# A change to a kernel

A Trainium2 kernel in raw Bass. Each change is traced through the code before it is run; then its result is given, and at the end why.

## The inputs

From the reference program:

~~~python
D_MODEL = 1024
BATCH = 1
SEQ = 256
DEPTH = 1
RWKV_HEADS = 8
RWKV_HD = 64
RWKV_W = RWKV_HEADS * RWKV_HD
DECAY_LORA = 64
ICLR_LORA = 64
VRES_LORA = 32
GATE_LORA = 128
LNX_EPS = 64e-5
SB_HEADS = 8
SB_HD = 64
SB_W = SB_HEADS * SB_HD
SB_BLOCK = 128
MEM_LEN = 256
MEM_HEADS = 4
MEM_HD = 128
MEM_W = MEM_HEADS * MEM_HD
N_BRANCH = 3
BRANCH_W = 512
D_FF = 2816
CONV_W = 3
NORM_EPS = 1e-6
RWKV_SPLITS = (RWKV_W, RWKV_W, RWKV_W, DECAY_LORA, ICLR_LORA, GATE_LORA)
RWKV_COLS = sum(RWKV_SPLITS)
IN_COLS = RWKV_COLS + 3 * SB_W + MEM_W + N_BRANCH * D_MODEL
DEPTH_2 = 2
N_A = DEPTH_2 // 2
N_B = DEPTH_2 - N_A
M_HEADS = 4
M_DQK = 128
M_DV = D_MODEL // M_HEADS
M_CHUNK = 64
M_SPLITS = [M_HEADS * M_DQK, 2 * M_HEADS * M_DQK, 2 * M_HEADS * M_DQK + M_HEADS * M_DV,
            2 * M_HEADS * M_DQK + 2 * M_HEADS * M_DV, 2 * M_HEADS * M_DQK + 2 * M_HEADS * M_DV + M_HEADS]
M_IN = 2 * M_HEADS * M_DQK + 2 * M_HEADS * M_DV + 2 * M_HEADS
A_HEADS = 8
MOBA_TOPK = 3
def setup_inputs(seed=0):
    out = dict(first_inputs(seed))
    for name, value in second_inputs(seed + 1).items():
        if name != "x":
            out[name + "_2"] = value
    return out
def setup_inputs(seed=0):
    import zlib
    import numpy as np
    out = dict(_drawn_inputs(seed))
    spreads = {}
    factors = {'decay_w2': 6.812,
     'iclr_a0': 4.123,
     'k_k': 4.18,
     'k_a': 2.86,
     'lnx_g': 3.355,
     'lnx_b': 8.0,
     'sb_q_norm_g': 6.12,
     'sb_k_norm_g': 5.764,
     'mem_norm_g': 8.0,
     'mem_q_norm_g': 8.0,
     'mem_k_norm_g': 8.0,
     'conv_b': 3.658,
     'a_h_norm_2': 5.182,
     'kv_norm_2': 8.0,
     'k_norm_2': 8.0,
     'b_norm_2': 8.0,
     'b_q_norm_2': 8.0,
     'f_conv_b_2': 6.134}
    for name, (base, spread) in spreads.items():
        noise = np.random.default_rng([zlib.crc32(name.encode()), seed]).standard_normal(out[name].shape)
        drawn = base * np.exp(spread * noise) if base else spread * noise
        out[name] = __import__('jax').numpy.asarray(drawn.astype(out[name].dtype))
    for name, factor in factors.items():
        out[name] = (out[name] * factor).astype(out[name].dtype)
    return out
~~~

## The kernel

This version passes the check below. Parts that the changes do not touch are left out, as marked.

~~~python
from contextlib import ExitStack
import concourse.bass as bass
from concourse import mybir
import numpy as np
F32 = mybir.dt.float32
F32R = mybir.dt.float32r
ALU = mybir.AluOpType
ACT = mybir.ActivationFunctionType
AX = mybir.AxisListType
P = 128
T = 256
TT = T // P
D = 1024
KD = D // P
# ... lines 15 to 20 left out
RING = 8
# ... lines 22 to 24 left out
PARAMS = [("n1", 8), ("mg", 8), ("mu", 14), ("w0", 4), ("a0", 4), ("kk", 4), ("ka", 4), ("rk", 4),
          ("lg", 4), ("lb", 4), ("sbq", 1), ("sbk", 1), ("mq", 1), ("mk", 1), ("n2", 8),
          ("an", 8), ("bi", 1), ("bf", 1), ("ah", 8), ("kvn", 8), ("kn", 1), ("bn", 8), ("bq", 1),
          ("f0", 8), ("f1", 8)]
for _f in range(3):
    PARAMS += [(f"cw{_f}", 3 * 2 * KF), (f"cb{_f}", 2 * KF)]
PCOL, _at = {}, 0
for _n, _k in PARAMS:
# ... lines 33 to 40 stand in the diff
for _n, _k in CONSTS + CONSTS2:
    CCOL[_n] = (_at, _k)
    _at += _k
NCON = _at
NCON1 = CCOL[CONSTS2[0][0]][0]
def constants():
# ... lines 47 to 53 left out
    put("ident", np.eye(P))
    put("ones", np.ones((P, P)))
    put("bones", same * 1.0)
    strict, incl = same & (s < t), same & (s <= t)
    put("mask4", np.concatenate([strict * 1.0, incl * 1.0, incl * 1.0, strict * -1.0], 1))
    lev = []
    for m in (1, 2, 4, 8, 16, 32):
        off = (s // (2 * m) == t // (2 * m)) & ((s // m) % 2 == 1) & ((t // m) % 2 == 0)
        lev.append(np.eye(P) - off)
    put("lev", np.concatenate(lev, 1))
    put("rev", (s >= t) * 1.0)
    z = np.zeros((P, P))
    put("negS", np.concatenate([(s >= t) * NEG, z, (s >= t) * NEG], 1))
# ... lines 67 to 71 left out
    cos, sin = np.ones((P, T)), np.zeros((P, T))
# ... lines 73 to 81 left out
    put("scan", np.tile((np.arange(T) % CH != 0) * 1.0, (P, 1)))
# ... lines 83 to 86 left out
    put("one", np.ones((P, T)))
    put("eps", np.tile(np.array([[1e-6, 64e-5]]), (P, 1)))
# ... lines 89 to 91 left out
LIN = ([f"rw{u}" for u in range(7)] + ["sq0", "sq1", "sk0", "sk1", "sv0", "sv1", "mq0", "mq1",
# ... lines 93 to 107 left out
SLOT_END = slot_ends()
# ... lines 109 to 133 left out
def program(nc, ins, out):
    ctx = ExitStack()
    with ctx:
        sems = {}
        def sem(name):
            if name not in sems:
                sems[name] = ctx.enter_context(nc.semaphore(name))
            return sems[name]
# ... lines 142 to 155 left out
        def freed(name):
            return free(name), unit[name][1] // 4 + 1
        KB = 256
        ARENA = 201
        MID = 104.5
        arena = ctx.enter_context(nc.sbuf_tensor("arena", [P, int(MID * KB)], F32))
        arena2 = ctx.enter_context(nc.sbuf_tensor("arena2", [P, int((ARENA - MID) * KB)], F32))
# ... lines 163 to 169 stand in the diff
            at = int(kb * KB) + off
            half = int(MID * KB)
            assert at >= half or at + c * n <= half
            v = arena[:, at:at + c * n] if at < half else arena2[:, at - half:at - half + c * n]
            return v.rearrange("p (c n) -> p c n", c=c) if c > 1 else v
        ring = [view(4 * i, 1, SLOT * P) for i in range(RING)]
        upper = [view(32 + 4 * i, 1, SLOT * P) for i in range(HRING)]
        con1 = view(48, 1, NCON1)
        par = view(57.75, 1, NPAR)
        assert NCON1 <= 9.75 * KB and NPAR <= 2.75 * KB
        small = view(60.5, 1, 128)
        rstd = view(61, 1, T)
        wgate = view(62, KD, 8)
        HH = view(62.5, KD, T)
        HL = view(70.5, KD, T)
        base = 78.5
        ys = view(base, 12, T)
        pb = view(base + 12, 14, T)
        YH = view(base + 12, 12, T)
        T2 = view(base + 12, 4, 512)
        r0 = base + 26
        SG = view(r0, 4, T)
        LC = view(r0 + 4, 4, T)
        AA = view(r0 + 8, 4, T)
        GG = view(r0 + 12, 4, T)
        lora = view(r0 + 12, 1, 1024)
        K1 = view(r0 + 16, 4, T)
        AR = view(r0 + 20, 8, T)
        KM = view(r0 + 28, 4, T)
        BN = view(r0 + 32, 4, T)
# ... lines 200 to 205 stand in the diff
        MM = view(r0 + 4, TT, 512)
        SA = view(r0 + 8, TT, 512)
        z0 = r0 + 40
        z1 = z0 + 16
        mv = view(z0, TT, 512)
        sbv = view(z0 + 4, TT, 512)
        memH = view(z0 + 8, KD, T)
        tok = view(z0, 8, 512)
        sgm = view(z0, 2, T)
        prod = view(z0 + 2, 1, T)
        sbqk = view(z1, 8, T)
        mqk = view(z1 + 8, 8, T)
        zb = view(z1 + 16, 8, 384)
        memT = view(z1 + 16, KD, T)
        mP = view(z1 + 16, 2, 512)
        mPT = view(z1 + 20, 2, 512)
        eb = view(z1 + 28, 8, 384)
        sqs = view(z1 + 16, 8, T)
        sqm = view(z1 + 28, 8, T)
        quad = view(z1, 16, 384)
        MP = view(z1 + 24, 16, P)
        X = view(z1 + 24, 4, 512)
        XT = view(z1 + 32, 4, 512)
        YT = view(z1 + 24, 4, T)
        YQ = view(z1 + 28, 4, T)
        xT = view(z1 + 32, KD, T)
        mg = view(z1, KD, T)
        mgH = view(z1 + 8, KD, T)
        AH = view(r0, KF, T)
        AL = view(r0 + 22, KF, T)
        acc = view(z0 + 4, 2, 512)
# ... lines 237 to 242 stand in the diff
        og = view(base + 16, KD, T)
        rowLF = view(base + 24, 1, T)
        rowF = view(base + 25, 1, T)
        rowG = view(base + 26, 1, T)
        rowM2 = view(base + 27, 1, 2 * T)
        rowT = view(base + 29, 1, T)
# ... lines 249 to 257 left out
        h2L = view(z1 + 8, KD, T)
        ak = view(base + 8, KD, T)
        aq = view(base + 16, KD, T)
        av = view(base + 26, TT, D)
        ao = view(base + 34, KD, T)
        aoH = view(base + 74, KD, T)
        con2 = view(z1 + 24, 1, NCON - NCON1)
        asq = {"q": view(base + 42, KD, T), "k": view(z1, KD, T)}
        atm = {"q": view(base + 50, KD, T), "k": view(z1 + 16, KD, T)}
# ... lines 267 to 269 left out
        def cst(name, rows=P):
            at, k = CCOL[name]
            if at >= NCON1:
                return con2[0:rows, at - NCON1:at - NCON1 + k]
            return con1[0:rows, at:at + k]
        def pcol(name, i=0, rows=P):
            return par[0:rows, PCOL[name] + i:PCOL[name] + i + 1]
        ident, ones, bones = cst("ident"), cst("ones"), cst("bones")
        eps6, epsln = con1[:, CCOL["eps"][0]:CCOL["eps"][0] + 1], con1[:, CCOL["eps"][0] + 1:CCOL["eps"][0] + 2]
        omm = small[:, 0:14]
        PRE = SLOT_END["mv1"] + 3
        UPS = KF
        def fr(ap):
            first = ap.tensor.name == arena.name
            row = int(MID * KB) if first else int((ARENA - MID) * KB)
            part_, at = ap.offset // row, ap.offset % row + (0 if first else int(MID * KB))
            for (a, b), place in zip(places, rounded):
                if a * KB <= at < b * KB:
                    w = int((b - a) * KB)
                    return bass.AP(tensor=place, offset=part_ * w + at - int(a * KB),
                                   ap=[[w, ap.ap[0][1]]] + [list(x) for x in ap.ap[1:]])
            raise AssertionError(at / KB)
        def rd(ap):
            return fr(ap).bitcast(F32)
        def bc(ap, n):
            return ap.unsqueeze(1).to_broadcast([ap.shape[0], n, ap.shape[1]])
        def ready(eng, name, n=1):
            eng.wait_ge(sem(name), n)
        def up_loop(eng, body):
            for j in range(4):
                body(0, j)
            with eng.Fori(1, UPS // 4) as i:
                for j in range(4):
                    body(i, j)
            for j in range(UPS % 4):
                body(UPS // 4, j)
# ... lines 306 to 319 stand in the diff
                    sp.wait_ge(sem("slots_used"), i * RING + (j - RING + 1))
                    slot(i, j)
            ready(sp, "x_final", 4)
            sp.dma_start(out, xT).then_inc(sem("stored"), 16)
            sp.wait_ge(sem("stored"), 16)
        @block.tensor
        def _(pe):
            state = {"slot": 0, "blk": 0, "A": 0, "B": 0, "inc": False}
# ... lines 328 to 333 left out
            def weights(n):
                s, b = state["slot"], state["blk"]
# ... lines 336 to 339 left out
                if state["blk"] == SLOT:
                    state["slot"], state["blk"] = s + 1, 0
                c = slice(b * P, (b + n) * P)
                return fr(upper[s % HRING][:, c]), fr(ring[s % RING][:, c])
# ... lines 344 to 348 left out
            def part(x, *at):
                return fr(x[0][at]), fr(x[1][at])
# ... lines 351 to 359 left out
            def project(names, src, wait=None, nk=KD):
                for n, name in enumerate(names):
                    o = open_(name)
                    for m in range(2):
                        for k in range(nk):
                            w = weights(1)
                            if wait and n == 0 and m == 0:
                                pe.wait_ge(sem(wait), k + 1)
                            last = mm3(o[:, m * T:(m + 1) * T], w, part(src, slice(0, P), k), k == 0, k == nk - 1)
                    close(last, name)
            def project_tok(names, src, wait=None):
                o = [open_(n) for n in names]
                for k in range(KD):
                    w = weights(4)
                    if wait:
                        pe.wait_ge(sem(wait), k + 1)
                    for t in range(TT):
                        last = mm3(o[t][:, :], w, part(src, slice(0, P), k, slice(t * P, (t + 1) * P)),
# ... lines 378 to 386 stand in the diff
            def reduce_pairs(names, lhs, src, s, n0=0):
                for u, name in enumerate(names):
# ... lines 389 to 401 stand in the diff
                    o = open_(f"{name}{u}")
                    ready(pe, "lora_in", need)
                    for m in range(2):
                        c = 2 * u + m
                        last = mm(o[:, m * T:(m + 1) * T], lora[lo:hi, col + c * P:col + (c + 1) * P],
                                  pb[lo:hi, ch, :], True, True)
                    close(last, f"{name}{u}")
            reduce_pairs(["kn0", "kn1"], bones, BN, "kk_sq")
            project(["sk0", "sk1"], H)
            project_tok(["sv0", "sv1"], H)
            project(["mq0", "mq1"], H)
            project(["mk0", "mk1"], M, "h_m")
            project_tok(["mv0", "mv1"], M)
            reduce_pairs(["sqn0", "sqn1", "skn0", "skn1"], bones, sqs, "sb_sq")
            reduce_pairs(["mqn0", "mqn1", "mkn0", "mkn1"], ones, sqm, "mem_sq")
            reduce_pairs(["bon0", "bon1"], bones, BN, "bonus_in")
# ... lines 418 to 425 left out
            for h in range(8):
                o = open_(f"cs{h}")
                ready(pe, "sb_sp", h // 4 + 1)
                mm(o[:, 0:384], cst("rev"), eb[:, h, :], True, False)
                close(mm(o[:, P:T], ones, eb[:, h, T:T + P], False, True), f"cs{h}")
# ... lines 431 to 708 left out
            for h in range(8):
# ... lines 710 to 720 left out
                hs = slice(h * P, (h + 1) * P)
# ... lines 722 to 724 left out
            project([f"bo{u}" for u in range(4)], (aoH, ao))
            ffn(2, "r6")
            assert state["A"] == len(LIN) and state["B"] == len(SM)
            assert state["slot"] == ins["w"].shape[0] and state["blk"] == 0
        @block.scalar
        def _(act):
            own = [0]
            def step(ins_):
                own[0] += 1
                ins_.then_inc(sem("act_step"), 1)
                act.wait_ge(sem("act_step"), own[0])
            def split_one(s, use):
                act.wait_ge(sem(f"w{s % RING}"), use * 16)
                A(fr(upper[s % HRING]), ring[s % RING], ACT.Copy).then_inc(sem("w_upper"), 1)
            def split_to(end):
                while split[0] < min(end, nslots):
                    s = split[0]
                    if s >= HRING:
                        ready(act, "slots_used", s - HRING + 1)
                    split_one(s, s // RING + 1)
                    split[0] += 1
            split, nslots = [0], ins["w"].shape[0]
            def take(name):
                if name in SLOT_END:
                    split_to(SLOT_END[name] + 2)
                act.wait_ge(*full(name))
                return bank(name)
            def upper_of(tag, src, dst, n=KD, w=1):
                for k in range(n):
                    ready(act, f"{tag}_f", k + 1)
                    A(fr(dst[:, k * w:(k + 1) * w, :]), src[:, k * w:(k + 1) * w, :], ACT.Copy)\
                        .then_inc(sem(f"{tag}_upper"), 1)
            def release(ins_, name):
                ins_.then_inc(free(name), 1)
            def A(o, i, f, **kw):
                return nc.scalar.activation(o, i, f, **kw)
            def rms(tag, name, src, sq, sd):
                A(sq, src, ACT.Square).then_inc(sem(f"sq_{tag}"), 1)
                o = take(name)
                release(A(sd, o[:, 0:T], ACT.Sqrt, bias=eps6, scale=1.0 / D), name)
            def inverse_root(names, dst, n, s):
                for u, name in enumerate(names):
                    release(A(dst[:, 2 * u:2 * u + 2, :], take(name)[:, :], ACT.Ln, bias=eps6,
                              scale=1.0 / n), name)
                for u, name in enumerate(names):
# ... lines 770 to 802 stand in the diff
            for name, dst, b in (("dl", SG, "w0"), ("al", AA, "a0")):
                for u in range(2):
                    o = take(f"{name}{u}")
                    for m in range(2):
                        c = 2 * u + m
                        last = A(dst[:, c, :], o[:, m * T:(m + 1) * T], ACT.Sigmoid, bias=pcol(b, c))
                        if m == 0:
                            last.then_inc(sem("act_aux"), 1)
                    release(last, f"{name}{u}")
            copy2("gl0", GT[:, 0:2, :])
            copy2("gl1", GT[:, 2:4, :])
            for u in range(2):
                release(A(KM[:, 2 * u:2 * u + 2, :], take(f"kn{u}")[:, :], ACT.Sqrt), f"kn{u}")
# ... lines 816 to 818 left out
            step(A(GG, LC, ACT.Exp, scale=-DECAY))
            ready(act, "cum_prev")
            A(LC, LC, ACT.Exp, scale=DECAY).then_inc(sem("decays"), 1)
            A(SG, SG, ACT.Exp, scale=-DECAY).then_inc(sem("decays"), 1)
# ... lines 823 to 832 left out
            split_to(PRE)
            for f in range(2):
                hs = slice(4 * f, 4 * f + 4)
                act.wait_ge(*freed(f"z{4 * f + 3}"))
                ready(act, "mem_n", 4)
                step(A(eb[:, hs, :], zb[:, hs, :], ACT.Abs))
                step(A(eb[:, hs, :], eb[:, hs, :], ACT.Exp, scale=-1.0))
                A(eb[:, hs, :], eb[:, hs, :], ACT.Ln, bias=1.0).then_inc(sem("sb_ln"), 1)
# ... lines 841 to 843 left out
            for c in range(4):
                o = take(f"so{c}")
                A(ys[0:64, 4 + c, :], o[0:64, 0:T], ACT.Copy).then_inc(sem("act_aux"), 1)
                release(A(ys[64:128, 4 + c, :], o[64:128, T:2 * T], ACT.Copy), f"so{c}")
            def mem_exp(h):
                ready(act, "mem_max", h + 1)
                o = take(f"ms{h}")
                for t in range(TT):
                    last = A(mP[:, h % 2, t * T:(t + 1) * T], o[:, t * T:(t + 1) * T], ACT.Exp,
                             bias=small[:, 24 + 2 * h + t:25 + 2 * h + t], scale=P ** -0.5,
# ... lines 854 to 856 left out
                release(last, f"ms{h}")
            mem_exp(0)
            for h in range(4):
# ... lines 860 to 862 left out
                release(A(ys[:, 8 + h, :], take(f"mo{h}")[:, 0:T], ACT.Copy), f"mo{h}")
            for t in range(TT):
                for n, name in enumerate("vbka"):
                    name = f"tr{t}.{name}"
                    release(A(tok[:, 4 * t + n, :], take(name)[:, :], ACT.Copy,
                              scale=-1.0 if n == 3 else 1.0), name)
# ... lines 869 to 877 left out
            A(fr(YH[:, 4:12, :]), ys[:, 4:12, :], ACT.Copy).then_inc(sem("ys_upper"), 1)
            for c in range(4):
                o = take(f"y{c}")
                A(YT[0:64, c, :], o[0:64, 0:T], ACT.Copy).then_inc(sem("act_aux"), 1)
                release(A(YT[64:128, c, :], o[64:128, T:2 * T], ACT.Copy), f"y{c}")
            for u in range(2):
                release(A(YQ[:, 2 * u:2 * u + 2, :], take(f"var{u}")[:, :], ACT.Sqrt, bias=epsln,
                          scale=1.0 / 64), f"var{u}")
            ready(act, "ys")
            A(fr(YH[:, 0:4, :]), ys[:, 0:4, :], ACT.Copy).then_inc(sem("ys_upper"), 1)
            act.dma_start(xT, ins["x"]).then_inc(sem("ld_x2"), 16)
            def merged_upper(m):
                ready(act, "merged", m + 1)
                A(fr(mgH[:, m, :]), mg[:, m, :], ACT.Copy).then_inc(sem("merged_upper"), 1)
# ... lines 892 to 895 left out
                A(sgm[:, i % 2, :], take(name)[:, 0:T], ACT.Sigmoid).then_inc(sem("gate"), 1)
                if i % 3 == 0 and i:
                    merged_upper(i // 3 - 1)
            merged_upper(KD - 1)
            def ffn(f, rms_, xready):
                for u in range(4):
# ... lines 902 to 907 stand in the diff
                s0 = SLOT_END[f"up{f}.0"] - 2
                assert split[0] == s0 + 2
                a0 = unit[f"up{f}.0"][1]
                def up(i, j):
                    ai = a0 + j
                    u = i * 4 + j
                    for s in (s0 + 2 * j + 2, s0 + 2 * j + 3):
                        ready(act, "slots_used", i * 8 + (s - HRING + 1))
                        split_one(s, i + (s // RING + 1))
# ... lines 917 to 919 left out
                    for m in range(2):
                        cc = u * 2 + (PCOL[f"cw{f}"] + 4 * KF + m)
                        cb = u * 2 + (PCOL[f"cb{f}"] + m)
                        A(acc[:, j % 2, m * T:(m + 1) * T], psA[ai % 4][:, m * T:(m + 1) * T], ACT.Identity,
                          scale=par[:, bass.ds(cc, 1)], bias=par[:, bass.ds(cb, 1)])\
# ... lines 925 to 929 left out
            def after_down(f, x):
                for u in range(4):
                    split_to(SLOT_END[f"down{f}.{u}"] + 2)
# ... lines 933 to 935 left out
            rms("l", "r3", xT, sq8, rstd)
            upper_of("h_l", HL, HH)
            for n, name in enumerate(("lq0", "lq1")):
                release(A(lqk[:, 2 * n:2 * n + 2, :], take(name)[:, :], ACT.Copy, scale=P ** -0.5), name)
# ... lines 940 to 945 left out
            step(A(rowT[0:4, :], rowLF[0:4, :], ACT.Abs))
            step(A(rowT[0:4, :], rowT[0:4, :], ACT.Exp, scale=-1.0))
            A(rowT[0:4, :], rowT[0:4, :], ACT.Ln, bias=1.0).then_inc(sem("f_ln"), 1)
            for u in range(4):
                release(A(og[:, 2 * u:2 * u + 2, :], take(f"lo{u}")[:, :], ACT.Sigmoid), f"lo{u}")
            split_to(SLOT_END["lo3"] + 3)
            step(A(small[:, 88:96], take("gcol")[:, 0:8], ACT.Copy))
            A(small[:, 96:97], small[:, 88:89], ACT.Copy).then_inc(free("gcol"), 1)
            for h in range(4):
                ready(act, "e_in", h + 1)
                step(A(ET[:, h % 2, 0:T], ET[:, h % 2, 0:T], ACT.Exp, scale=-1.0, bias=small[:, 88 + h:89 + h]))
                A(ET[:, h % 2, T:T + P], ET[:, h % 2, T:T + P], ACT.Exp, scale=-1.0,
                  bias=small[:, 92 + h:93 + h]).then_inc(sem("e_out"), 1)
                if h >= 2:
                    ready(act, "l_den", h - 1)
                release(A(EM[:, h % 2, :], take(f"mb{h}")[:, T:2 * T], ACT.Exp, scale=-1.0), f"mb{h}")
                A(dn[:, h % 2, :], take(f"dn{h}")[:, 0:T], ACT.Abs).then_inc(free(f"dn{h}"), 1)
            for u in range(2):
                release(A(hsd[:, 2 * u:2 * u + 2, :], take(f"hn{u}")[:, :], ACT.Sqrt, bias=eps6,
                          scale=1.0 / T), f"hn{u}")
            upper_of("hr", hr, hrH, 4, 2)
            ffn(1, "r4", ("aw", "x3"))
            after_down(1, "x4")
            rms("a", "r5", xT, sq8, rstd)
            upper_of("h_b", h2L, h2H)
            upper_of("h_a", HL, HH)
# ... lines 972 to 974 left out
            pair = [slice(2 * u, 2 * u + 2) for u in range(4)]
# ... lines 976 to 982 left out
            split_to(SLOT_END["bv11"] + 3)
            def a_exp(h):
# ... lines 985 to 987 left out
                for t in range(TT):
                    s = slice(t * P, 3 * P if t else P)
                    last = A(aP[:, h % 3, s], aS[:, h % 3, s], ACT.Exp,
                             bias=small[:, 56 + 2 * h + t:57 + 2 * h + t], scale=P ** -0.5,
# ... lines 992 to 995 left out
            for h in range(8):
                if h < 6:
                    a_exp(h + 2)
                release(A(aPT[:, h % 2, :], take(f"at{h}")[:, 0:384], ACT.Copy), f"at{h}")
                release(A(ao[:, h, :], take(f"ao{h}")[:, 0:T], ACT.Copy), f"ao{h}")
                act.wait_ge(*freed(f"ao{h}"))
                A(fr(aoH[:, h, :]), ao[:, h, :], ACT.Copy).then_inc(sem("ao_upper"), 1)
            ffn(2, "r6", ("bo", "x5"))
            for u in range(4):
                split_to(SLOT_END[f"down2.{u}"] + 2)
        @block.gpsimd
        def _(pool):
            def mul(o, a, b):
                return nc.gpsimd.tensor_tensor(o, a, b, ALU.mult)
            def rest_of(tag, x, upper_, done, n=KD, w=1):
                for k in range(n):
                    ready(pool, f"{tag}_upper", k + 1)
# ... lines 1013 to 1020 stand in the diff
                mul(BN[:, s, :], K1[:, s, :], K1[:, s, :]).then_inc(sem("kk_sq"), 1)
            ready(pool, "cum", 4)
            pool.wait_ge(*freed("dl1"))
            nc.gpsimd.tensor_tensor(SG, LC, SG, ALU.subtract).then_inc(sem("cum_prev"), 1)
            for n, (src, dst, names, s) in enumerate(((sbqk, sqs, ("sq0", "sq1", "sk0", "sk1"), "sb_sq"),
                                                      (mqk, sqm, ("mq0", "mq1", "mk0", "mk1"), "mem_sq"))):
                pool.wait_ge(*freed("mv1"))
                for u, name in enumerate(names):
                    pool.wait_ge(*freed(name))
                    c = slice(2 * u, 2 * u + 2)
                    mul(dst[:, c, :], src[:, c, :], src[:, c, :]).then_inc(sem(s), 1)
            ready(pool, "fm", 3)
            nc.gpsimd.memset(SG, 0.0).then_inc(sem("zeros"), 1)
            nc.gpsimd.memset(view(r0 + 28, 1, 512), 0.0).then_inc(sem("zeros"), 1)
            for g in range(4):
                pool.wait_ge(*freed(f"qd{4 * g + 3}"))
                v = quad[:, 4 * g:4 * g + 4, 0:P]
                nc.gpsimd.tensor_tensor(v, v, bc(ident, 4), ALU.add).then_inc(sem("LT"), 1)
            for u in range(2):
                s = slice(2 * u, 2 * u + 2)
                pool.wait_ge(*freed(f"mean{u}"))
                mul(YQ[:, s, :], YT[:, s, :], YT[:, s, :]).then_inc(sem("y_sq"), 1)
            def ffn(f):
                rest_of(f"h_f{f}", HL, HH, f"h_f{f}")
                def up(i, j):
                    u = i * 4 + j
                    n0 = u * 2 + f * UPS * 2
                    hi, hr_, lr_ = [x[:, bass.ds(u, 1), :].rearrange("p a n -> p (a n)")
                                    for x in (rd(AH), fr(AH), fr(AL))]
                    ready(pool, "silu", u + (f * UPS + 1))
                    mul(gv[:, j % 2, :], sil[:, j % 2, :], acc[:, j % 2, T:2 * T])\
# ... lines 1052 to 1055 left out
                    nc.gpsimd.tensor_tensor(lr_, gv[:, j % 2, :], hi, ALU.subtract)\
# ... lines 1057 to 1059 left out
            rest_of("h_l", HL, HH, "h_l")
            for u in range(2):
                ready(pool, "l_hr", 4 * u + 4)
                s = slice(4 * u, 4 * u + 4)
                mul(sq2[:, s, :], hr[:, s, :], hr[:, s, :]).then_inc(sem("l_sq"), 1)
# ... lines 1065 to 1067 left out
            rest_of("h_a", HL, HH, "h_a")
            for x, src, n0 in (("q", aq, 0), ("k", ak, 4)):
                for u in range(4):
                    pool.wait_ge(*freed(f"b{x}{u}"))
                    s = slice(2 * u, 2 * u + 2)
                    mul(asq[x][:, s, :], src[:, s, :], src[:, s, :]).then_inc(sem("a_sq"), 1)
                for u in range(4):
                    ready(pool, "a_n", n0 + u + 1)
                    s = slice(2 * u, 2 * u + 2)
                    mul(atm[x][:, s, :], src[:, s, :], bc(cst("cos"), 2)).then_inc(sem("a_cos"), 1)
# ... lines 1078 to 1080 left out
        def _(dve):
# ... lines 1082 to 1087 left out
            def step(ins_):
                mark(ins_)
                settle()
            def split_one(s, done):
                ready(dve, "w_upper", done)
                tt(fr(ring[s % RING]), ring[s % RING], rd(upper[s % HRING]), ALU.subtract)\
                    .then_inc(sem("w_rest"), 1)
            def split_to(end):
                while split[0] < min(end, nslots):
                    split_one(split[0], split[0] + 1)
                    split[0] += 1
            def pump(n=1):
                split_to(min(split[0] + n, PRE))
            split, nslots = [0], ins["w"].shape[0]
            def take(name):
                if name in SLOT_END:
                    split_to(SLOT_END[name] + 2)
                dve.wait_ge(*full(name))
                return bank(name)
            def release(ins_, name):
                ins_.then_inc(free(name), 1)
            V = nc.vector
            def tt(o, a, b, op):
                return V.tensor_tensor(o, a, b, op)
            def stt(o, a, s, b, op0, op1):
                return V.scalar_tensor_tensor(out=o, in0=a, scalar=s, in1=b, op0=op0, op1=op1)
            def norm(tag, name, src, dst, g, sd):
                dve.wait_ge(*freed(name))
                step(V.reciprocal(sd, sd))
                for k in range(KD):
                    stt(dst[:, k, :], src[:, k, :], pcol(g, k), sd, ALU.mult, ALU.mult)\
                        .then_inc(sem(f"h_{tag}_f"), 1)
# ... lines 1120 to 1143 stand in the diff
                    .then_inc(sem("kk_in"), 1)
            split_to(21)
            dve.wait_ge(*freed("dl1"))
            for c in range(4):
                V.tensor_tensor_scan(LC[:, c, :], cst("scan"), SG[:, c, :], 0.0, ALU.mult, ALU.add)\
                    .then_inc(sem("cum"), 1)
            for u in range(2):
                dve.wait_ge(*freed(f"kn{u}"))
            step(V.tensor_scalar(KM, KM, 1e-12, None, ALU.max))
            pump(2)
            step(V.reciprocal(KM, KM))
            pump(2)
            step(tt(K1, K1, KM, ALU.mult))
            dve.wait_ge(*freed("al1"))
            ready(dve, "decays", 2)
            mark(tt(AR[:, 0:4, :], K1, SG, ALU.mult))
            pump()
            settle()
            mark(tt(K1, K1, AA, ALU.mult))
            tt(AR[:, 4:8, :], r_, GG, ALU.mult).then_inc(sem("fm"), 1)
            pump()
            settle()
            tt(K1, K1, LC, ALU.mult).then_inc(sem("fm"), 1)
            for c in range(4):
                mark(V.tensor_scalar(AA[:, c, :], AA[:, c, :], -1.0, pcol("ka", c), ALU.add, ALU.mult))
# ... lines 1169 to 1171 left out
            step(stt(KM, AA, 1.0, k_, ALU.add, ALU.mult))
            for c in range(4):
                mark(stt(BN[:, c, :], r_[:, c, :], pcol("rk", c), KM[:, c, :], ALU.mult, ALU.mult))
            pump()
            settle()
            tt(LC, KM, LC, ALU.mult).then_inc(sem("fm"), 1)
            V.memset(small[:, 120:121], 0.0).then_inc(sem("bonus_in"), 1)
            V.memset(small[:, 121:122], 0.0).then_inc(sem("bonus_in"), 1)
            def head_norm(inv, dst, tag, g, n0=0):
                for u in range(4):
                    c = slice(2 * u, 2 * u + 2)
                    ready(dve, f"{tag}_inv", n0 + u + 1)
                    stt(dst[:, c, :], dst[:, c, :], g[u], inv[:, c, :], ALU.mult, ALU.mult)\
                        .then_inc(sem(f"{tag}_n"), 1)
            split_to(PRE)
            head_norm(sqs, sbqk, "sb", [pcol("sbq")] * 2 + [pcol("sbk")] * 2)
            head_norm(sqm, mqk, "mem", [pcol("mq")] * 2 + [pcol("mk")] * 2)
            for u in range(2):
                c = slice(2 * u, 2 * u + 2)
                release(tt(BN[:, c, :], take(f"bon{u}").rearrange("p (c n) -> p c n", c=2), v_[:, c, :],
                           ALU.mult), f"bon{u}")
            ready(dve, "sb_n", 4)
            for h in range(8):
                release(stt(zb[:, h, :], take(f"z{h}")[:, 0:384], 0.125, cst("negS"), ALU.mult, ALU.add),
                        f"z{h}")
            for f in range(2):
# ... lines 1198 to 1200 left out
                stt(eb[:, hs, :], zb[:, hs, :], 0.0, eb[:, hs, :], ALU.max, ALU.add).then_inc(sem("sb_sp"), 1)
# ... lines 1202 to 1225 left out
            def lev(l):
# ... lines 1227 to 1248 left out
            tt(fr(ys[:, 4:12, :]), ys[:, 4:12, :], rd(YH[:, 4:12, :]), ALU.subtract).then_inc(sem("ys_split"), 1)
# ... lines 1250 to 1290 left out
            tt(ys[:, 0:4, :], YT, GT, ALU.mult).then_inc(sem("ys"), 1)
            ready(dve, "ys_upper", 2)
            tt(fr(ys[:, 0:4, :]), ys[:, 0:4, :], rd(YH[:, 0:4, :]), ALU.subtract).then_inc(sem("ys_split"), 1)
            def merged_rest(m):
                ready(dve, "merged_upper", m + 1)
                tt(fr(mg[:, m, :]), mg[:, m, :], rd(mgH[:, m, :]), ALU.subtract).then_inc(sem("merged_rest"), 1)
            for m in range(KD):
                for n in range(3):
# ... lines 1299 to 1302 left out
                    if n == 0:
                        release(tt(mg[:, m, :], g, o[:, T:2 * T], ALU.mult), name)
# ... lines 1305 to 1308 left out
                    release(tt(prod, g, o[:, T:2 * T], ALU.mult), name)
                    dve.wait_ge(*freed(name))
                    if n == 1:
                        step(tt(mg[:, m, :], mg[:, m, :], prod, ALU.add))
                    else:
                        tt(mg[:, m, :], mg[:, m, :], prod, ALU.add).then_inc(sem("merged"), 1)
                        ready(dve, "merged", m + 1)
            merged_rest(KD - 1)
            def residual(names, s):
                for u, name in enumerate(names):
                    c = slice(2 * u, 2 * u + 2)
                    step(tt(xT[:, c, :], xT[:, c, :], take(name).rearrange("p (c n) -> p c n", c=2), ALU.add))
                    V.memset(small[:, 124:125], 0.0).then_inc(free(name), 1)
                    V.memset(small[:, 125:126], 0.0).then_inc(sem(s), 1)
            def ffn(f, rms_, g, s):
                norm(f"f{f}", rms_, xT, HL, g, rstd)
                a0, s0 = unit[f"up{f}.0"][1], SLOT_END[f"up{f}.0"] - 2
                assert split[0] == s0 + 2
                def up(i, j):
# ... lines 1328 to 1333 left out
                    for back in (1, 2):
                        for m in range(2):
                            cc = u * 2 + (PCOL[f"cw{f}"] + (2 - back) * 2 * KF + m)
                            d = acc[:, j % 2, m * T + back:(m + 1) * T]
                            last = stt(d, psA[ai % 4][:, m * T:(m + 1) * T - back], par[:, bass.ds(cc, 1)], d,
                                       ALU.mult, ALU.add)
                            last.then_inc(sem(f"taps"), 1)
                        dve.wait_ge(sem("taps"), u * 4 + (f * UPS * 4 + 2 * back))
                    V.memset(small[:, 126:127], 0.0).then_inc(sem(f"freeA{ai % 4}"), 1)
                    V.memset(small[:, 127:128], 0.0).then_inc(sem("conv"), 1)
                up_loop(dve, up)
# ... lines 1345 to 1350 stand in the diff
            norm("l", "r3", xT, HL, "an", rstd)
            split_to(SLOT_END["lv11"] + 2)
            o = take("gt")
            mark(V.tensor_scalar(rowG[0:4, :], o[0:4, 0:T], pcol("bi", 0, 4), None, ALU.add))
            settle()
            release(V.tensor_scalar(rowLF[0:4, :], o[0:4, T:2 * T], pcol("bf", 0, 4), None, ALU.add), "gt")
# ... lines 1357 to 1359 left out
            step(stt(rowLF[0:4, :], rowLF[0:4, :], 0.0, rowT[0:4, :], ALU.min, ALU.subtract))
            step(V.tensor_tensor_scan(rowF[0:4, :], cst("one", 4), rowLF[0:4, :], 0.0, ALU.mult, ALU.add))
            tt(rowG[0:4, :], rowG[0:4, :], rowF[0:4, :], ALU.subtract).then_inc(sem("g_row"), 1)
            ready(dve, "g_row")
            step(V.tensor_tensor_scan(rowM2[0:4, 0:T], cst("one", 4), rowG[0:4, :], 0.0, ALU.mult, ALU.max))
            tt(rowM2[0:4, T:2 * T], rowM2[0:4, 0:T], rowF[0:4, :], ALU.add).then_inc(sem("m_row"), 1)
            split_to(SLOT_END["lo3"] + 3)
            for h in range(4):
# ... lines 1368 to 1370 left out
                mark(tt(ET[:, h % 2, 0:T], o[:, 0:T], cst("posI"), ALU.add))
                settle()
                tt(ET[:, h % 2, T:T + P], o[:, P:T], cst("posI")[:, 0:P], ALU.add).then_inc(sem("e_in"), 1)
                ready(dve, "e_out", h + 1)
                release(tt(SS[:, h % 2, :], ET[:, h % 2, :], take(f"sc{h}")[:, 0:384], ALU.mult), f"sc{h}")
# ... lines 1376 to 1378 left out
                step(tt(d, d, EM[:, h % 2, :], ALU.max))
                V.reciprocal(d, d).then_inc(sem("l_den"), 1)
                ready(dve, "l_den", h + 1)
                o = take(f"nm{h}")
                for e in range(2):
                    tt(hr[:, 2 * h + e, :], o[:, e * T:(e + 1) * T], d, ALU.mult).then_inc(sem("l_hr"), 1)
                ready(dve, "l_hr", 2 * h + 2)
                V.memset(small[:, 118:119], 0.0).then_inc(free(f"nm{h}"), 1)
            for u in range(2):
                dve.wait_ge(*freed(f"hn{u}"))
                step(V.reciprocal(hsd[:, 2 * u:2 * u + 2, :], hsd[:, 2 * u:2 * u + 2, :]))
            for h in range(4):
                for e in range(2):
                    c = 2 * h + e
                    mark(stt(hr[:, c, :], hr[:, c, :], pcol("ah", c), hsd[:, h, :], ALU.mult, ALU.mult))
            settle()
            for c in range(KD):
                if c % 2 == 0:
                    dve.wait_ge(*freed(f"lo{c // 2}"))
                if c % 2:
                    c2 = slice(c - 1, c + 1)
                    tt(hr[:, c2, :], hr[:, c2, :], og[:, c2, :], ALU.mult).then_inc(sem("hr_f"), 1)
# ... lines 1401 to 1406 left out
            def rope(x, dst, n0, spare, end):
                for u in range(4):
# ... lines 1409 to 1414 left out
                    tt(dst[:, c, :], asq[x][:, c, :], atm[x][:, c, :], ALU.add).then_inc(sem("a_rope"), 1)
# ... lines 1416 to 1462 left out
def kernel(**inputs):
# ... lines 1464 to 1468 left out
    rw, sq, sk, sv, mq, gates = [w_in[:, cut[i]:cut[i + 1]] for i in range(6)]
# ... lines 1470 to 1486 left out
    par = np.zeros((P, NPAR), np.float32)
# ... lines 1488 to 1515 left out
    ins = {k[3:]: nc.dram_tensor(k, v.shape, F32, kind="ExternalInput").ap() for k, v in arrays.items()}
# ... lines 1517 to 1520 left out
~~~

## The check

Each version is built for the chip and then run in the instruction-level simulator with its race detector on. The run must end, and the outputs must be finite and agree with the reference within bounds. A version can fail by a data race, a semaphore race, a deadlock, NaN or inf, wrong values, a read of memory that it has not written, or a refusal by the build. The simulator fills memory that was never written with NaN and refuses most reads of bytes that still belong to an earlier tile. The race detector takes semaphore waits and drains, with what follows from them, as order. Queue order serves between TensorE's matmuls and transposes, except in the row-tile case below; on another engine it does not order a compute instruction's write after an earlier compute instruction's read, whatever the distance. It also counts as data races, when nothing orders them, two engines on one PSUM bank and 32-partition quadrant, reads included; two matmuls from different row tiles of one tiling mode into one bank and quadrant; and two Pool instructions in which different Q7 cores both read or both write the same 16 partitions, the cores being counted from each operand's start partition. A wait on an engine's compute instruction covers its earlier compute instructions. Most reads of SBUF or PSUM bytes last written under another tensor's name are refused, padding included.

## Change 1, to the kernel above

~~~diff
--- before.py
+++ after.py
@@ -33,8 +33,10 @@
     PCOL[_n] = _at
     _at += _k
 NPAR = _at
-CONSTS = [("ident", P), ("ones", P), ("bones", P), ("mask4", 4 * P), ("lev", 6 * P), ("rev", P),
-          ("negS", 3 * P), ("scan", T), ("eps", 2)]
+NPAR1 = PCOL["cw0"]
+CONSTS = [("ones", P), ("eps", 2), ("ident", P), ("bones", P), ("mask4", 4 * P), ("lev", 6 * P), ("rev", P),
+          ("negS", 3 * P), ("scan", T)]
+NCON0 = P + 2
 CONSTS2 = [("posI", 2 * P), ("negC", 3 * P), ("cos", T), ("sin", T), ("rot", P), ("sel", 4 * P),
            ("one", T)]
 CCOL, _at = {}, 0
@@ -163,7 +165,7 @@
         start = nc.sbuf_base - ARENA * KB * 4
         places = [(4 * i, 4 * i + 4) for i in range(RING + HRING)] + [
             (62.5, 70.5), (70.5, 78.5), (78.5, 90.5), (90.5, 102.5), (104.5, 126.5), (126.5, 148.5),
-            (152.5, 160.5), (160.5, 168.5), (168.5, 176.5), (176.5, 184.5)]
+            (152.5, 160.5), (160.5, 168.5), (168.5, 176.5), (176.5, 184.5), (184.5, 192.5)]
         rounded = [nc.alloc_sbuf_tensor_at(f"rounded{i}", [P, int((b - a) * KB)], F32R,
                                            offset=start + int(a * 1024)) for i, (a, b) in enumerate(places)]
         def view(kb, c, n, off=0):
@@ -200,6 +202,7 @@
         GT = view(r0 + 36, 4, T)
         sq1 = view(r0 + 28, KD, T)
         rstdm = view(r0 + 36, 1, T)
+        sqx = view(r0, KD, T)
         ST = [None, view(r0, 4, P), view(r0, 4, P, 512), view(r0 + 28, 4, P)]
         UT = view(r0 + 20, 4, T)
         ZZ = view(r0 + 16, TT, 512)
@@ -237,6 +240,9 @@
         sil = view(z0 + 8, 2, T)
         gv = view(z0 + 10, 2, T)
         sq8 = view(z1, KD, T)
+        xgH = view(z1 + 8, KD, T)
+        xgL = view(z1 + 24, KD, T)
+        raw = view(z0, 2, 512)
         assert z1 + 40 <= ARENA
         lqk = view(base, 8, T)
         lv = view(base + 8, TT, D)
@@ -306,14 +312,16 @@
         block = ctx.enter_context(nc.Block())
         @block.sync
         def _(sp):
-            sp.dma_start(xT, ins["x"]).then_inc(sem("ld_x"), 16)
-            sp.dma_start(con1, ins["con"][:, 0:NCON1]).then_inc(sem("ld_con"), 16)
             nslots = ins["w"].shape[0]
             assert nslots % RING == 0
             def slot(i, j):
                 sp.dma_start(ring[j], ins["w"][bass.ds(i * RING + j, 1), :, :]
                              .rearrange("a p n -> p (a n)")).then_inc(sem(f"w{j}"), 16)
-            for j in range(RING):
+            slot(0, 0)
+            for n in range(2):
+                c = slice(4 * n, 4 * n + 4)
+                sp.dma_start(xT[:, c, :], ins["x"][:, c, :]).then_inc(sem(f"ld_x{n}"), 16)
+            for j in range(1, RING):
                 slot(0, j)
             with sp.Fori(1, nslots // RING) as i:
                 for j in range(RING):
@@ -378,9 +386,9 @@
                                    k == 0, k == KD - 1, turn=True)
                         if k == KD - 1:
                             close(last, names[t])
-            def sum_squares(name, tag, sq):
+            def sum_squares(name, tag, sq, n=1):
                 o = open_(name)
-                ready(pe, f"sq_{tag}")
+                ready(pe, f"sq_{tag}", n)
                 for k in range(KD):
                     last = mm(o[:, 0:T], ones, sq[:, k, :], k == 0, k == KD - 1)
                 close(last, name)
@@ -389,13 +397,17 @@
                     o = open_(name)
                     ready(pe, s, n0 + u + 1)
                     close(mm(o[:, :], lhs, src[:, 2 * u:2 * u + 2, :], True, True), name)
+            H, M = (HH, HL), (memH, memT)
+            project(["rw0"], (xgH, xgL), "xg")
+            project(["rw1"], (xgH, xgL))
             pe.wait_ge(sem("ld_con"), 16)
-            H, M = (HH, HL), (memH, memT)
-            sum_squares("rx", "x", sq1)
-            sum_squares("rm", "m", sq1)
-            project([f"rw{u}" for u in range(7)], H, "h_x")
-            project(["sq0", "sq1"], H)
+            sum_squares("rx", "x", sqx, KD)
+            project(["rw2"], (xgH, xgL))
+            sum_squares("rm", "m", sq1, KD)
+            project([f"rw{u}" for u in range(3, 7)], (xgH, xgL))
+            project(["sq0", "sq1"], H, "h_x")
             pe.wait_ge(sem("ld_lora"), 48)
+            pe.wait_ge(sem("ld_con1"), 16)
             for name, lo, hi, col, ch, need in (("dl", 0, 64, 0, 12, 1), ("al", 64, 128, 0, 12, 1),
                                                ("gl", 0, 128, 512, 13, 2)):
                 for u in range(2):
@@ -770,33 +782,47 @@
                     act.wait_ge(*freed(name))
                     c = dst[:, 2 * u:2 * u + 2, :]
                     A(c, c, ACT.Exp, scale=-0.5).then_inc(sem(s), 1)
-            act.dma_start(memT, ins["mem"]).then_inc(sem("ld_mem"), 16)
-            act.dma_start(par, ins["par"]).then_inc(sem("ld_par"), 16)
+            act.dma_start(con1[:, 0:NCON0], ins["con"][:, 0:NCON0]).then_inc(sem("ld_con"), 16)
+            act.dma_start(par[:, 0:NPAR1], ins["par"][:, 0:NPAR1]).then_inc(sem("ld_par"), 16)
+            act.wait_ge(sem("ld_par"), 16)
+            act.wait_ge(sem("w0"), 16)
+            split_to(1)
+            for k in range(KD):
+                act.wait_ge(sem(f"ld_x{k // 4}"), 16)
+                A(fr(xgH[:, k, :]), xT[:, k, :], ACT.Copy, scale=pcol("n1", k)).then_inc(sem("xg_upper"), 1)
+                if k == 3:
+                    act.dma_start(memT, ins["mem"]).then_inc(sem("ld_mem"), 16)
+                    act.dma_start(con1[:, NCON0:NCON1], ins["con"][:, NCON0:NCON1]).then_inc(sem("ld_con1"), 16)
+            split_to(4)
             act.dma_start(lora[0:64, 0:512], ins["decay_w2"]).then_inc(sem("ld_lora"), 16)
             act.dma_start(lora[64:128, 0:512], ins["iclr_a2"]).then_inc(sem("ld_lora"), 16)
             act.dma_start(lora[:, 512:1024], ins["gate_g2"]).then_inc(sem("ld_lora"), 16)
             act.dma_start(wgate, ins["wg"]).then_inc(sem("ld_wg"), 16)
-            act.wait_ge(sem("ld_x"), 16)
+            act.dma_start(par[:, NPAR1:NPAR], ins["par"][:, NPAR1:NPAR]).then_inc(sem("ld_par2"), 16)
             act.wait_ge(sem("ld_con"), 16)
-            rms("x", "rx", xT, sq1, rstd)
-            act.wait_ge(sem("ld_mem"), 16)
-            rms("m", "rm", memT, sq1, rstdm)
-            split_to(4)
-            upper_of("h_x", HL, HH)
-            upper_of("h_m", memT, memH)
-            act.wait_ge(sem("ld_par"), 16)
+            split_to(6)
+            release(A(rstd, take("rx")[:, 0:T], ACT.Sqrt, bias=eps6, scale=1.0 / D), "rx")
+            split_to(8)
+            release(A(rstdm, take("rm")[:, 0:T], ACT.Sqrt, bias=eps6, scale=1.0 / D), "rm")
             ready(act, "omm")
-            for u in range(7):
-                o = take(f"rw{u}")
+            def shift_own(u):
+                act.wait_ge(*freed(f"rw{u}"))
                 for m in range(2):
                     c = 2 * u + m
-                    A(pb[:, c, :], o[:, m * T:(m + 1) * T], ACT.Copy, scale=omm[:, c:c + 1])\
+                    A(pb[:, c, :], raw[:, u % 2, m * T:(m + 1) * T], ACT.Copy, scale=omm[:, c:c + 1])\
                         .then_inc(sem("shift1"), 1)
+            for u in range(7):
+                split_to(SLOT_END[f"rw{u}"] + 2)
+                shift_own(u)
+                if u == 3:
+                    upper_of("h_x", HL, HH)
+                if u == 5:
+                    upper_of("h_m", memT, memH)
             def copy2(name, dst):
                 release(A(dst, take(name)[:, :], ACT.Copy), name)
             copy2("sq0", sbqk[:, 0:2, :])
             copy2("sq1", sbqk[:, 2:4, :])
-            act.wait_ge(*freed("rw6"))
+            ready(act, "shift2", 7)
             split_to(21)
             A(pb[0:64, 12, :], pb[0:64, 12, :], ACT.Tanh).then_inc(sem("lora_in"), 1)
             A(pb[:, 13, :], pb[:, 13, :], ACT.Sigmoid).then_inc(sem("lora_in"), 1)
@@ -902,6 +928,7 @@
                     split_to(SLOT_END[xready[0] + str(u)] + 2)
                 ready(act, xready[1], 4)
                 if f == 0:
+                    act.wait_ge(sem("ld_par2"), 16)
                     act.dma_start(con2, ins["con"][:, NCON1:NCON]).then_inc(sem("ld_con2"), 16)
                 rms(f"f{f}", rms_, xT, sq8, rstd)
                 upper_of(f"h_f{f}", HL, HH)
@@ -1013,8 +1040,15 @@
                     c = slice(k * w, (k + 1) * w)
                     nc.gpsimd.tensor_tensor(fr(x[:, c, :]), x[:, c, :], rd(upper_[:, c, :]), ALU.subtract)\
                         .then_inc(sem(done), 1)
+            for k in range(KD):
+                pool.wait_ge(sem(f"ld_x{k // 4}"), 16)
+                mul(sqx[:, k, :], xT[:, k, :], xT[:, k, :]).then_inc(sem("sq_x"), 1)
+            pool.wait_ge(sem("ld_mem"), 16)
+            for k in range(KD):
+                mul(sq1[:, k, :], memT[:, k, :], memT[:, k, :]).then_inc(sem("sq_m"), 1)
             rest_of("h_x", HL, HH, "h_x")
             rest_of("h_m", memT, memH, "h_m")
+            pool.wait_ge(sem("ld_con1"), 16)
             ready(pool, "kk_in", 4)
             for u in range(2):
                 s = slice(2 * u, 2 * u + 2)
@@ -1120,24 +1154,50 @@
             dve.wait_ge(sem("ld_par"), 16)
             V.tensor_scalar(omm, par[:, PCOL["mu"]:PCOL["mu"] + 14], -1.0, 1.0, ALU.mult, ALU.add)\
                 .then_inc(sem("omm"), 1)
-            dve.wait_ge(sem("ld_x"), 16)
-            dve.wait_ge(sem("ld_con"), 16)
-            norm("x", "rx", xT, HL, "n1", rstd)
-            dve.wait_ge(sem("ld_mem"), 16)
-            split_to(4)
-            norm("m", "rm", memT, memT, "mg", rstdm)
-            for u in range(7):
+            split_to(1)
+            for k in range(KD):
+                ready(dve, "xg_upper", k + 1)
+                stt(fr(xgL[:, k, :]), xT[:, k, :], pcol("n1", k), rd(xgH[:, k, :]), ALU.mult, ALU.subtract)\
+                    .then_inc(sem("xg"), 1)
+            split_to(6)
+            dve.wait_ge(*freed("rx"))
+            step(V.reciprocal(rstd, rstd))
+            def scaled(u):
                 o = take(f"rw{u}")
+                if u >= 2:
+                    ready(dve, "shift1", 2 * u - 2)
+                    ready(dve, "shift2", u - 1)
+                release(tt(raw[:, u % 2, :].rearrange("p (m n) -> p m n", m=2),
+                           o.rearrange("p (m n) -> p m n", m=2), bc(rstd, 2), ALU.mult), f"rw{u}")
+            def shifted(u):
                 for m in range(2):
                     c = 2 * u + m
-                    ready(dve, "shift1", 2 * u + 2)
-                    last = stt(pb[:, c, 1:T], o[:, m * T:(m + 1) * T - 1], pcol("mu", c), pb[:, c, 1:T],
-                               ALU.mult, ALU.add)
+                    ready(dve, "shift1", 2 * u + m + 1)
+                    dve.wait_ge(*freed(f"rw{u}"))
+                    last = stt(pb[:, c, 1:T], raw[:, u % 2, m * T:(m + 1) * T - 1], pcol("mu", c),
+                               pb[:, c, 1:T], ALU.mult, ALU.add)
                     if m == 0:
                         mark(last)
-                release(last, f"rw{u}")
+                    else:
+                        last.then_inc(sem("shift2"), 1)
+            scaled(0)
+            scaled(1)
+            for u in range(2):
+                shifted(u)
+                scaled(u + 2)
+            for k in range(KD):
+                stt(HL[:, k, :], xT[:, k, :], pcol("n1", k), rstd, ALU.mult, ALU.mult)\
+                    .then_inc(sem("h_x_f"), 1)
+            for u in range(2, 5):
+                shifted(u)
+                scaled(u + 2)
+                if u == 3:
+                    norm("m", "rm", memT, memT, "mg", rstdm)
+            shifted(5)
+            shifted(6)
             settle()
-            dve.wait_ge(*freed("rw6"))
+            ready(dve, "shift2", 7)
+            dve.wait_ge(sem("ld_con1"), 16)
             r_, k_, v_ = pb[:, 0:4, :], pb[:, 4:8, :], pb[:, 8:12, :]
             for c in range(4):
                 V.tensor_scalar(K1[:, c, :], k_[:, c, :], pcol("kk", c), None, ALU.mult)\
@@ -1345,6 +1405,7 @@
                 split[0] = s0 + 2 * UPS + 2
                 residual([f"down{f}.{u}" for u in range(4)], s)
             dve.wait_ge(sem("ld_x2"), 16)
+            dve.wait_ge(sem("ld_par2"), 16)
             residual([f"wo{u}" for u in range(4)], "x1")
             ffn(0, "r2", "n2", "x2")
             dve.wait_ge(sem("ld_con2"), 16)
~~~

### Trace

1. Hunks in order.
- Constants: `ones` and `eps` come first, `NCON0 = 130`, and `NPAR1 = PCOL["cw0"]`.
- `places` gains (184.5, 192.5).
- New views: `sqx` 104.5–112.5 KiB, `xgH` 168.5–176.5, `xgL` 184.5–192.5, `raw` 144.5–148.5.
- Sync: slot 0, then x in two halves on `ld_x0`/`ld_x1`, then slots 1–7.
- PE: `rw0`, `rw1` before `rx`, `rw2` before `rm`; counts of 8 on `sq_x`/`sq_m`; a `ld_con1` wait.
- ACT: split loads, `xgH`, `shift_own` from `raw`.
- ACT `ffn`: `ld_par2` wait.
- Pool: squares into `sqx`, `sq1`; `ld_con1` wait.
- DVE: `xgL`, `scaled`, `shifted`, semaphores `xg`, `shift2`, and a later `ld_par2` wait.

2. Constants. The first load covers columns 0–129: `ones` 0–127, `eps` 128–129. `eps6` and `epsln` take their columns from `CCOL`. Is `put` positional? The body is left out, but the passing order of `put` calls places `cos` before `one` and `eps` while `CONSTS` held `eps` before `CONSTS2`, so it goes by name. First uses of the rest: PE `bones` after `ld_con1`, Pool `ident` after its `ld_con1`, DVE `scan` and `negS` after its own. ACT's printed reads of `con1` are only `eps`. Closed.

3. Parameters. `n1`, `mu`, `mg` lie before `cw0`, in the first load. `cw0`, `cb0` are first read in `up`. ACT waits `ld_par2` at `f == 0`, DVE before `residual`. Each of `ld_con`, `ld_con1`, `ld_par`, `ld_par2`, `ld_x0`, `ld_x1` has one DMA and is waited at 16, the full count that the Trainium skill (DMA: Bandwidth & Descriptors) requires. The existing `ld_x2` and `ld_con2` keep distinct names, since the new x names end at 1.

4. Names of bytes. `xgH` is written through `fr` and read through `fr` or `rd` of place (168.5, 176.5). `xgL` falls in the new place and is written and read through `fr`. Without that entry `fr` would raise its `AssertionError`. Later `mqk`, `zb`, `eb`, `sqm` and `con2` reuse those bytes under the arena name. Writers under that name fill them before the reads: `copy`, `stt`, Abs, `mul`, DMA. `raw`, `sqx` and `sq1` are plain arena2; 104.5 × 256 equals `half`, so `sqx` lies in arena2 whole.

5. PE start. `SLOT` is 8 blocks (4 KiB rows), HRING is 4, and each `rw` takes 16 blocks, so 2 slots; `SLOT_END["rw0"]` is 2. ACT splits 0, makes `xgH` (8 × `xg_upper`), then splits 1–3. DVE splits 0, makes `xgL`, then `split_to(6)`. Slots 4 and 5 need ACT, which needs `slots_used` 1 and 2, which needs PE's first matmuls on slots 1 and 2. DVE does slots 1 and 2 before it waits on slot 4. No cycle.

6. Does `rx`/`rm` block? PE runs `rw1` on slots 2, 3, which DVE has finished, then waits `sq_x` 8 from Pool, which depends only on loads. ACT takes `rx`, then `split_to(8)` needs `slots_used` 4 = first matmul of `rw2`. PE `rw2` needs slots 4, 5, inside DVE's first 6. `rm` waits `sq_m` 8 from Pool after `ld_mem`; ACT issued that load at k = 3. Closed.

7. The DVE/ACT pipeline, first trips. DVE `scaled(0)`, `scaled(1)` release `rw0`, `rw1`. ACT waits `freed("rw0")`, writes pb 0, 1 (`shift1` 1, 2), then pb 2, 3. DVE `shifted(0)` waits `shift1` 1, 2. `scaled(2)` needs `shift1` 2, `shift2` 1, and split 8, which ACT reached before `rm`. `scaled(3)` needs split 10; ACT at u = 3 does it after `shift_own(2)`, which needs only `scaled(2)`. Slots 8, 9 need `slots_used` 6 = first matmul of `rw3`.

8. Middle. ACT after `shift_own(3)` enters `upper_of("h_x")` and waits `h_x_f` 8. DVE writes `HL` right after `scaled(3)`, so ACT is released. `scaled(4)` needs split 12: ACT at u = 4, `slots_used` 8 = first matmul of `rw4`, whose slot 8 was split at `scaled(3)`. `scaled(5)` needs split 14: ACT at u = 5, `slots_used` 10 = first matmul of `rw5`. Then ACT waits `h_m_f`; DVE runs `norm("m")` straight after `scaled(5)`. If it stood after `scaled(6)` there would be a cycle, because split 16 is behind `upper_of("h_m")`. It does not.

9. Last. `scaled(6)` needs split 16: ACT at u = 6, `slots_used` 12 = first matmul of `rw6`. `shifted(5)` waits `shift1` 12, `shifted(6)` waits 14, both given. ACT then takes `sq0` (split 18, full from slots 14, 15) and `sq1` (split 20). `sq1` needs `w_rest` 18; DVE, past `shift2` 7 and the `K1` scalings, reaches `split_to(21)` and finishes 16, 17 from ACT's 18. ACT waits `shift2` 7 and splits the last of the 21. Closed.

10. `raw` reuse. `scaled(u)` overwrites `raw[u % 2]`. Readers of unit u−2: ACT, whose second copy raises `shift1` to 2u−2, waited exactly; DVE, whose second tap raises `shift2` to u−1, waited, covering the marked m = 0 tap. `shifted(u)` reads `raw` after `freed(rw{u})`, raised by the writing `tt` itself. The Trainium skill (VectorE: DVE Perf Modes) warns that a same-engine read-after-write is not safe by the drain; here that semaphore serves. `pb[c]` is read after `shift1` 2u+m+1, exactly the copy of chunk c.

11. Later owners. Does `mv` at 144.5 race with ACT's own last read of `raw`? Its writer is left out; if ACT, the chain `shift1` 14 → DVE tap → `shift2` 7 → ACT covers it, and if DVE, `shift1` 14 and `shift2` 7 are waited. `GT` over `rstdm`: DVE's reads precede `shift2` 7. `SG`/`LC` over `sqx`: `rx` was taken by ACT, and DVE waits `freed("dl1")`. Pool's `BN` over its own `sq1` write: `kk_in` follows DVE's `freed("rm")`, which follows PE's wait on `sq_m`. `mqk` over `xgH`: `mq0` full comes after `rw6` on PE. `sqm` over `xgL` and `xT`: Pool waits `freed("mv1")`, later than all those reads.

12. In-place `norm("m")` lacks an `ld_mem` wait, and Pool reads memT. Chain: `ld_mem` → Pool → `sq_m` 8 → PE → ACT → `freed("rm")` → DVE. Both are ordered. DVE's read of `xT` follows `xg_upper`, raised after ACT's `ld_x` waits.

13. Operands. `scaled` has one PSUM input and one SBUF input, inside the one-PSUM-input limit of the Trainium skill (PSUM). Pool touches only SBUF. Copy with a `[P, 1]` scale already appeared with `omm`. PSUM banks of `rw` units are read by DVE after full and reused after free.

14. Values. (n1·x)W times the token's rstd equals the norm before W; layout is channel × token, rstd broadcast over partitions, so `bc(rstd, 2)` matches both halves. The tap at t uses `raw` at t−1, already scaled with its own rstd. `xgL` is the exact remainder of `xgH` up to rounding. `H` still feeds `sq0` onward, waited by `h_x`.

15. Weighing. No fault found. The riskiest new access is the two-slot `raw`, closed by `ready(dve, "shift1", 2 * u - 2)` and `ready(dve, "shift2", u - 1)`; the tightest progress point is `norm("m")` before `scaled(6)`. Residual doubt sits in lines left out, such as `open_` and `mark`. The forecast is a pass.

Verdict before the run: it passes the check (chance of passing: 88 in 100).

### Result

The version passed the check. It also gave the right result on a Trainium2 chip.

## Why change 1 passed

A near version failed with a semaphore race:

~~~text
SemaphoreRace: Pool (I-10453) waits for semaphore $101 ld_x >= 16, which can be met by SP (I-76) (incremented it to 16) and also by SP (I-77) (incremented it to 32): on hardware the wait may pass after either.
~~~

From that version to this one:

~~~diff
--- before.py
+++ after.py
@@ -321,5 +321,5 @@
             for n in range(2):
                 c = slice(4 * n, 4 * n + 4)
-                sp.dma_start(xT[:, c, :], ins["x"][:, c, :]).then_inc(sem("ld_x"), 16)
+                sp.dma_start(xT[:, c, :], ins["x"][:, c, :]).then_inc(sem(f"ld_x{n}"), 16)
             for j in range(1, RING):
                 slot(0, j)
@@ -789,5 +789,5 @@
             split_to(1)
             for k in range(KD):
-                act.wait_ge(sem("ld_x"), 16 * (k // 4 + 1))
+                act.wait_ge(sem(f"ld_x{k // 4}"), 16)
                 A(fr(xgH[:, k, :]), xT[:, k, :], ACT.Copy, scale=pcol("n1", k)).then_inc(sem("xg_upper"), 1)
                 if k == 3:
@@ -815,5 +815,5 @@
                 split_to(SLOT_END[f"rw{u}"] + 2)
                 shift_own(u)
-                if u == 2:
+                if u == 3:
                     upper_of("h_x", HL, HH)
                 if u == 5:
@@ -1042,5 +1042,5 @@
                         .then_inc(sem(done), 1)
             for k in range(KD):
-                pool.wait_ge(sem("ld_x"), 16 * (k // 4 + 1))
+                pool.wait_ge(sem(f"ld_x{k // 4}"), 16)
                 mul(sqx[:, k, :], xT[:, k, :], xT[:, k, :]).then_inc(sem("sq_x"), 1)
             pool.wait_ge(sem("ld_mem"), 16)
~~~

The place where it could most easily have broken is the load of x, now two DMAs in flight together on the sync queue. The near version put both on `ld_x`. Its message says that Pool's `ld_x >= 16` "can be met by SP (I-76)" and also by SP (I-77). I-76 and I-77 are likely the two x loads, since they are the only printed increments of `ld_x` in that version.

The skill page on DMA gives the chip rule. A DMA's 16 increments come from engines that finish independently, so early completions of the second load can fill the count of the first. A wait at 16 then does not prove that chunks 0 to 3 have landed.

In this version `sem(f"ld_x{n}")` gives each load its own semaphore. ACT and Pool wait with `sem(f"ld_x{k // 4}"), 16`: chunks 0 to 3 on `ld_x0`, chunks 4 to 7 on `ld_x1`. Each semaphore has one increment of 16, so only the full landing of that half meets the wait. DVE reads `xT` after `xg_upper`, which ACT raises after its own waits. In the kernel before the change, one DMA loaded x, and `ld_x` at 16 had one source.

The diff also moves `upper_of("h_x", HL, HH)` on ACT from `u == 2` to `u == 3`. That line has no part in the reported race. By the code it closes a cycle that the near version also had: ACT would wait for `h_x_f` with 8 slots split, while DVE writes `HL` only after `scaled(3)`, whose `take` needs 10. The message does not report this deadlock.

Stale data from the near version on a chip: not run.

The trace in hindsight. The deciding step is 3, which states that each load semaphore it lists "has one DMA and is waited at 16, the full count"; steps 12 and 5 to 9 carry it to the readers and through the slot counts. Step 8 follows the order that the move to `u == 3` makes safe. The last step names `raw` as the riskiest access, while the near version broke at the x loads that step 3 had closed.

Step 2 leans on left-out lines for `cos`, whose `put` is not printed; the printed order of `one` and `eps` carries the same point. Step 11 leaves the writer of `mv` open, and step 15 leaves `open_` and `mark`. The simulator pass and the correct chip result show no failure from these, but the chip run does not prove the absence of a rare race.

To carry over. When a change splits one DMA into several that are in flight together and consumers wait for part of the data, check that each DMA has its own semaphore or that every wait asks for the full total; a partial count on a semaphore that they share names no DMA.
